# A change to a kernel

A Trainium2 kernel in Tile. Each change is traced through the code before it is run; then its result is given, and at the end why.

## The inputs

From the reference program:

~~~python
D_MODEL = 1024
BATCH = 1
SEQ = 128
DEPTH = 4
DEC_BATCH = 1
DEC_SEQ = 512
PAST_LEN = 256
GRID_W = 64
N_MIXERS = 4
N_HGRN = (DEPTH + 3) // 4
N_SCONV = (DEPTH + 2) // 4
N_RGLRU = (DEPTH + 1) // 4
N_MLA = DEPTH // 4
DEEPNORM_ALPHA = (2 * DEPTH) ** 0.25
DEEPNORM_BETA = (8 * DEPTH) ** -0.25
HG_HEADS = 8
HG_KDIM = 128
HG_VDIM = D_MODEL // HG_HEADS
HG_F = HG_HEADS * HG_KDIM
HG_V = HG_HEADS * HG_VDIM
HG_CHUNK = 32
SC_WIDTH = D_MODEL
SC_KERNEL = 3
RG_WIDTH = D_MODEL
RG_HEADS = 4
RG_BLOCK = RG_WIDTH // RG_HEADS
RG_KERNEL = 4
RG_C = 8.0
MLA_HEADS = 16
MLA_Q_RANK = 384
MLA_KV_RANK = 256
MLA_NOPE = 64
MLA_ROPE = 32
MLA_VDIM = 64
ROPE_BASE = 10000.0
Q_BLOCK = 128
kernel_name = 'hybrid_flow_backbone_step'
f32 = jnp.float32
~~~

The reference program's inputs, by name, type and shape:

~~~text
x_prompt: float32 [1, 128, 1024]
x_sample: float32 [1, 512, 1024]
state_hgrn: float32 [1, 1, 2, 8, 128, 128]
state_rglru: float32 [1, 1, 2, 1024]
cache_mla_ckv: float32 [1, 1, 256, 256]
cache_mla_kpe: float32 [1, 1, 256, 32]
c: float32 [1, 1024]
c_ctx: float32 [1024]
ada_w: float32 [4, 1024, 3072]
ada_b: float32 [4, 3072]
ln_g: float32 [4, 1024]
ln_b: float32 [4, 1024]
hg_w_in: float32 [1, 1024, 5120]
hg_lb_logits: float32 [2, 5, 1024]
hg_norm_g: float32 [1, 1024]
hg_w_out: float32 [1, 1024, 1024]
sc_w_in: float32 [1, 1024, 4096]
sc_conv_w: float32 [1, 3, 1024]
sc_conv_b: float32 [1, 1024]
sc_w_out: float32 [1, 1024, 1024]
rg_w_in: float32 [1, 1024, 2048]
rg_conv_w: float32 [1, 4, 1024]
rg_conv_b: float32 [1, 1024]
rg_w_gate: float32 [1, 2, 4, 256, 512]
rg_b_gate: float32 [1, 2, 4, 512]
rg_lambda: float32 [1, 2, 1024]
rg_w_out: float32 [1, 1024, 1024]
mla_w_in: float32 [1, 1024, 1696]
mla_q_norm: float32 [1, 384]
mla_kv_norm: float32 [1, 256]
mla_w_qb: float32 [1, 384, 1536]
mla_w_kvb: float32 [1, 256, 2048]
mla_w_out: float32 [1, 1024, 1024]
~~~

## The kernel

This version passes the check below. Parts that the changes do not touch are left out, as marked.

~~~python
import math
from contextlib import ExitStack
import numpy as np
import concourse.bass as bass
import concourse.tile as tile
from concourse import mybir
F32 = mybir.dt.float32
F32R = mybir.dt.float32r
U32 = mybir.dt.uint32
AF = mybir.ActivationFunctionType
ALU = mybir.AluOpType
AX = mybir.AxisListType
P = 128
D = 1024
KT = D // P
# ... lines 16 to 19 left out
SPL = (slice(0, 384), slice(384, T))
NT = T // P
HEADS = 8
# ... lines 23 to 39 left out
class Pair(list):
    pass
class Kernel:
    def __init__(self, ctx, tc, I, O, NL=4):
        self.ctx, self.tc, self.nc, self.I, self.O, self.NL = ctx, tc, tc.nc, I, O, NL
    def weights(self, items):
        self.wq = list(items)
        self.woff = [0]
        for parts in self.wq:
            self.woff.append(self.woff[-1] + sum(a * b for _, _, a, _, b in parts))
        self.wready = []
        self.wpos = 0
    def _prep(self):
# ... lines 53 to 56 left out
        n = sum(a * b for _, _, a, _, b in parts)
# ... lines 58 to 64 left out
        for _, _, a, _, b in parts:
# ... lines 66 to 70 left out
        self.wready.append((1, res))
    def _prep_pair(self):
# ... lines 73 to 106 left out
        self.wready.append((2, dict(a=part(wab, 0), b=part(wab, 1), d=part(wd, 0), s1=part(s13, 0), s3=part(s13, 1),
                                    s2=part(s24, 0), s4=part(s24, 1))))
    def pump(self, rate):
        self.credit += rate
        while self.adafin:
            self.adafin.pop(0)()
        while self.credit >= 1 and self.adaq:
            self.credit -= 1
            self.adaq.pop(0)()
        if not self.adaq:
            self.credit = 0
    def flush_ada(self):
        while self.adaq or self.adafin:
            (self.adafin or self.adaq).pop(0)()
    def next_w(self):
        self.pump(self.rate * (2 if self.wready and self.wready[0][0] == 2 else 1))
        while self.wpos < len(self.wq):
            have = sum(n for n, _ in self.wready)
            if isinstance(self.wq[self.wpos], Pair):
                if self.sw is None or have + 2 > NW:
                    break
                self._prep_pair()
            else:
                if have + 1 > NW - 1:
                    break
                self._prep()
        n, w = self.wready.pop(0)
        return w
    def split(self, out_h, out_l, src, he="act"):
        nc = self.nc
        if he == "act":
            nc.scalar.copy(out=out_h, in_=src)
        else:
            nc.vector.tensor_copy(out=out_h, in_=src)
        nc.vector.tensor_tensor(out=out_l, in0=src, in1=out_h.bitcast(F32), op=ALU.subtract)
    def mm3(self, ps, pairs, hook=None):
        nc = self.nc
        n = len(pairs)
        for i, (ah, al, bh, bl) in enumerate(pairs):
            if hook and i == hook[0]:
                hook[1]()
            nc.tensor.matmul(ps, lhsT=ah, rhs=bh, start=(i == 0), stop=False)
            nc.tensor.matmul(ps, lhsT=ah, rhs=bl, start=False, stop=False)
            nc.tensor.matmul(ps, lhsT=al, rhs=bh, start=False, stop=(i == n - 1))
    def mtile(self, nk=KT, xh=None, xl=None, halves=False):
        nc = self.nc
        xh = self.xh if xh is None else xh
        xl = self.xl if xl is None else xl
        wh, wl = self.next_w()
        if halves:
            ps = [self.psg.tile([P, 512], F32, name="psmh", tag="g") for _ in range(2)]
            out = [p[:, :HALF] for p in ps]
        else:
            ps = self.psmm.tile([P, 2, 512], F32, name="psmm", tag="mm")
# ... lines 161 to 166 stand in the diff
                                     start=(first and k == 0), stop=(last and k == nk - 1))
        return out
    def spair(self, pool, n):
        nc = self.nc
        w = self.next_w()
        N1, N2 = slice(HALF, T), slice(0, HALF)
        lo, hi = slice(0, 4), slice(4, KT)
        t = self.tops
        x = self.psmm.tile([P, 2, 512], F32, name="psx", tag="mm")[:, 0, :HALF]
        y, z = (self.psg.tile([P, 512], F32, name=f"ps{v}", tag="g")[:, :HALF] for v in "yz")
        def prod(ps, wk, b, first):
            (ah, al), (bh, bl) = w[wk], b
            for k in range(4):
                for u, v, st, en in ((ah, bh, True, False), (ah, bl, False, False), (al, bh, False, True)):
                    nc.tensor.matmul(ps, lhsT=u[:, k, :], rhs=v[:, k, :], start=(first and st and k == 0),
                                     stop=(en and k == 3), skip_group_check=True)
        def keep(ps, nm, tag=None):
            o = pool.tile([P, HALF], F32, name=nm, tag=tag or nm)
            with self.tc.high_priority():
                nc.scalar.copy(out=o, in_=ps)
            return o
        oa = pool.tile([P, T], F32, name=f"ca{n}", tag=f"ca{n}")
        ob = pool.tile([P, T], F32, name=f"cb{n}", tag="cb")
        prod(x, "a", [v[:, lo, N1] for v in (self.xh, self.xl)], True)
        p1 = keep(x, "p1")
        prod(y, "b", [v[:, hi, N1] for v in (self.xh, self.xl)], True)
        prod(x, "s2", t[2], False)
        u2 = keep(x, "u2")
        with self.tc.high_priority():
            nc.vector.tensor_tensor(out=oa[:, N1], in0=p1, in1=y, op=ALU.add)
        prod(z, "s1", t[1], True)
        p5 = keep(z, "p5")
        prod(x, "s3", t[3], False)
        u3 = keep(x, "u3", "p1")
        prod(z, "s4", [v[:, hi, N2] for v in (self.xh, self.xl)], False)
        with self.tc.high_priority():
            nc.vector.scalar_tensor_tensor(out=ob[:, N2], in0=u3, scalar=-1.0, in1=p5, op0=ALU.mult, op1=ALU.subtract)
            nc.vector.tensor_tensor(out=oa[:, N2], in0=u2, in1=z, op=ALU.add)
        prod(x, "d", t[4], False)
        with self.tc.high_priority():
            nc.scalar.mul(out=ob[:, N1], in_=x, mul=-1.0)
        return oa, ob
    def token_sums(self, pool):
        nc, o = self.nc, self.o
        N1, N2 = slice(HALF, T), slice(0, HALF)
        lo, hi = slice(0, 4), slice(4, KT)
# ... lines 213 to 225 left out
    def mpair(self):
        nc = self.nc
        ws = [self.next_w() for _ in range(2)]
        pss = []
        for c in SPL:
            ps = self.psmm.tile([P, 2, 512], F32, name="psmm", tag="mm")
            ps = ps[:, :, :c.stop - c.start]
            for n, (wh, wl) in enumerate(ws):
                hook = None
                if self.pend and n == 1:
                    hook, self.pend = (HOOK, self.pend), None
                self.mm3(ps[:, n, :], [(wh[:, k, :], wl[:, k, :], self.xh[:, k, c], self.xl[:, k, c])
                                       for k in range(KT)], hook)
            pss.append(ps)
# ... lines 240 to 243 left out
    def setup(self):
        nc, tc, ctx, I = self.nc, self.tc, self.ctx, self.I
        self.cp = ctx.enter_context(tc.tile_pool(name="cp", bufs=1))
# ... lines 247 to 249 left out
        self.psg = ctx.enter_context(tc.tile_pool(name="psg", bufs=4, space=bass.MemoryType.PSUM))
# ... lines 251 to 263 left out
        for l in range(4):
            m = cp.tile([P, 2, 2, KT], F32, name=f"mods{l}")
            self.mods.append(m)
        self.gate_dram = []
        for l in range(4):
            g = self.dp.tile([2, D], F32, name=f"gate_dram{l}")
            self.gate_dram.append(g)
        for s, nm in enumerate(("c", "c_ctx")):
            v = self.v(nm)
            th = cp.tile([P, KT], F32, name=f"cth{s}")
            nc.scalar.activation(out=th, in_=v, func=AF.Tanh, scale=0.5)
            nc.vector.tensor_scalar(out=th, in0=th, scalar1=0.5, scalar2=0.5, op0=ALU.mult, op1=ALU.add)
            nc.vector.tensor_tensor(out=self.csil[:, :, s], in0=th, in1=v, op=ALU.mult)
# ... lines 277 to 282 left out
    def ada_unit(self, l, c, u):
# ... lines 284 to 288 left out
        rows, cs = self.arows, slice(c * 256, (c + 1) * 256)
# ... lines 290 to 295 left out
        ps = self.psg.tile([P, 256], F32, name=f"psA{l}_{c}_{u}", tag="g")
        for k in (2 * u, 2 * u + 1):
            raw = self.rawp.tile([P, 1024], F32, name=f"araw{l}_{c}_{k}", tag="wraw")
            nc.sync.dma_start(out=raw, in_=self.I["ada_rest"][l, c, k])
            for j in range(4):
                nc.tensor.matmul(ps[32 * j:32 * j + 32, :], lhsT=self.csil[:, k, :], rhs=raw[:, j * 256:(j + 1) * 256],
                                 start=(k == 2 * u), stop=(k == 2 * u + 1), skip_group_check=True)
# ... lines 303 to 306 left out
        if c == 2:
            gd = self.gate_dram[l]
            for s in range(2):
                for j in range(4):
                    nc.sync.dma_start(out=gd[s:s + 1, j * 256:(j + 1) * 256], in_=rows[32 * j + s:32 * j + s + 1, cs])
            return
        self.adafin.append(lambda: self.ada_cols(l, c, rows))
    def ada_cols(self, l, c, rows):
        nc = self.nc
        pst = self.psg.tile([P, 2, P], F32, name=f"psT{l}_{c}", tag="g")
# ... lines 317 to 335 left out
    def load_bcast(self, l):
        nc, I = self.nc, self.I
        self.gateb = [self.bp.tile([P, D], F32, name=f"gateb{l}_{s}", tag=f"gateb{s}") for s in range(2)]
        for c in (slice(0, 256), slice(256, 512), slice(512, D)) if l == 1 else (slice(0, D),):
# ... lines 340 to 367 left out
    def outproj(self, l):
# ... lines 369 to 371 left out
        for i in (2, 3, 4, 0, 1) if last else () if l == 1 else range(NT):
            tok = slice(i * P, (i + 1) * P)
            self.split(oh[:, :, tok], ol[:, :, tok], o[:, :, tok])
        ctx = ExitStack()
        tp = ctx.enter_context(tc.tile_pool(name=f"op{l}", bufs=2, side="right"))
        pend = None
        stats = tp.tile([P, NT, 3, 6], F32, name=f"stats{l}", tag="stats", bufs=1)
        for q, (c0, cw) in enumerate(((0, 256), (256, 256), (512, 512))):
            if q < 2:
                ws = self.early[0] if last and q == 0 else [self.next_w() for _ in range(2)]
                kper = 4
            else:
                ws = [self.next_w() for _ in range(4)]
                kper = 2
            for i in range(NT):
                tok = slice(i * P, (i + 1) * P)
# ... lines 388 to 390 left out
                else:
                    ps = self.psg.tile([P, 512], F32, name=f"pso{l}_{q}_{i}", tag="g")
# ... lines 393 to 395 left out
                nc.vector.tensor_tensor(out=t1[:, :cw], in0=ps[:, :cw], in1=self.gateb[s][:, c0:c0 + cw],
                                        op=ALU.mult)
                if l == 1:
                    for v, op in ((self.lng, ALU.mult), (self.lnb, ALU.add)):
                        nc.vector.tensor_tensor(out=z[:, i, c0:c0 + cw], in0=z[:, i, c0:c0 + cw], in1=v[:, c0:c0 + cw],
                                                op=op)
                nc.vector.scalar_tensor_tensor(out=z[:, i, c0:c0 + cw], in0=z[:, i, c0:c0 + cw], scalar=ALPHA,
                                               in1=t1[:, :cw], op0=ALU.mult, op1=ALU.add)
                nc.vector.bn_stats(out=stats[:, i, q, :], in_=z[:, i, c0:c0 + cw])
                if q == 2:
                    if pend is not None:
                        pend()
                    pend = self.norm_tile(l, i, s, stats, tp, last)
        if pend is None:
            ctx.close()
            return
        def final():
            pend()
            ctx.close()
        self.pend = final
    def split_o(self, ks, tok):
        self.split(self.xh[:, ks, tok], self.xl[:, ks, tok], self.o[:, ks, tok])
    def norm_tile(self, l, i, s, stats, tp, last):
        nc, z = self.nc, self.z
        tok = slice(i * P, (i + 1) * P)
# ... lines 421 to 425 left out
        if last:
            for c in (slice(0, 512), slice(512, D)):
                nc.vector.scalar_tensor_tensor(out=z[:, i, c], in0=z[:, i, c], scalar=mv[:, 0:1], in1=self.lng[:, c],
                                               op0=ALU.subtract, op1=ALU.mult)
            for c in (slice(0, 512), slice(512, D)):
# ... lines 431 to 438 left out
        def rest():
            for j0 in range(0, KT, 4):
# ... lines 441 to 454 left out
                js = slice(j0, j0 + 4)
                self.split(self.xh[:, js, tok], self.xl[:, js, tok], h)
        return rest
    def silu2(self, pool, ps, nm, tags=None):
# ... lines 459 to 472 left out
    def start(self):
        nc, tc = self.nc, self.tc
        with ExitStack() as ctx:
            tp = ctx.enter_context(tc.tile_pool(name="st", bufs=2))
# ... lines 477 to 501 left out
            def part(q, u):
                raw = tp.tile([P, 2, 2, 256], F32, name=f"araw0_{q}_{u}", tag="araw", bufs=NA)
                nc.sync.dma_start(out=raw.rearrange("p k a n -> p (k a n)"), in_=self.I["ada_first"][4 * q + u])
                ps = acc[q % 2][:, q - q % 2, :]
                for k in range(2):
                    for j in range(4):
                        nc.tensor.matmul(ps[32 * j:32 * j + 32, :], lhsT=self.csil[:, 2 * u + k, :],
                                         rhs=raw[:, k, j // 2, (j % 2) * P:(j % 2) * P + P],
                                         start=(u == 0 and k == 0), stop=(u == 3 and k == 1), skip_group_check=True)
# ... lines 511 to 536 left out
    HG_ORDER = (("h", 0), ("h", 1), ("h", 2), ("g", 0), ("h", 3), ("g", 1), ("h", 4), ("g", 2), ("h", 5), ("g", 3),
                ("h", 6), ("g", 4), ("h", 7), ("g", 5), ("g", 6), ("g", 7))
    def hgrn(self):
        nc, tc, I = self.nc, self.tc, self.I
        with ExitStack() as ctx:
            gc = ctx.enter_context(tc.tile_pool(name="gc", bufs=1))
            g1 = ctx.enter_context(tc.tile_pool(name="g1", bufs=1))
            g2 = ctx.enter_context(tc.tile_pool(name="g2", bufs=2))
            gd = ctx.enter_context(tc.tile_pool(name="gd", bufs=2))
            m16 = gc.tile([P, 2, T], F32, name="m16")
            nc.gpsimd.memset(m16, 0.0)
            for w in range(2):
                nc.gpsimd.memset(m16[:, w, 15 * w::16], 1.0)
            mtri = gc.tile([P, 2, P], F32, name="mtri")
            nc.sync.dma_start(out=mtri, in_=I["mtri"])
            mb = gc.tile([P, 6, 40], F32, name="mb")
            nc.gpsimd.memset(mb, 0.0)
            for i, n in enumerate((2, 4, 8)):
                nc.gpsimd.memset(mb[:, i, 0::n], 1.0)
                nc.gpsimd.memset(mb[:, 3 + i, n - 1::n], 1.0)
            attm = []
            for d in range(2):
                a = gc.tile([P, T], F32, name=f"attm{d}")
                nc.vector.memset(a, 0.0)
                attm.append(a)
            ln64 = gc.tile([P, 1], F32, name="ln64")
            nc.vector.memset(ln64, 64 * math.log(2.0))
            lg = self.v("hg_lb_logits").rearrange("p (d l h) -> p d h l", d=2, l=5)
            mx = gc.tile([P, 2, HEADS], F32, name="lbmx")
            nc.vector.tensor_reduce(out=mx, in_=lg, axis=AX.X, op=ALU.max)
            ex = gc.tile([P, 2, HEADS, 5], F32, name="lbex")
            for l in range(5):
                nc.vector.tensor_tensor(out=ex[:, :, :, l], in0=lg[:, :, :, l], in1=mx, op=ALU.subtract)
            nc.scalar.activation(out=ex, in_=ex, func=AF.Exp)
            sm = gc.tile([P, 2, HEADS], F32, name="lbsm")
            nc.vector.tensor_reduce(out=sm, in_=ex, axis=AX.X, op=ALU.add)
            nc.vector.reciprocal(out=sm, in_=sm)
            lb = gc.tile([P, 2, HEADS], F32, name="lb")
            nc.vector.tensor_tensor(out=lb, in0=ex[:, :, :, 0], in1=sm, op=ALU.mult)
            c1 = gc.tile([P, 2, HEADS], F32, name="lbc1")
            nc.vector.tensor_scalar(out=c1, in0=lb, scalar1=-0.5, scalar2=0.5, op0=ALU.mult, op1=ALU.add)
            c0 = gc.tile([P, 2, HEADS], F32, name="lbc0")
            nc.vector.tensor_tensor(out=c0, in0=lb, in1=c1, op=ALU.add)
            nc1 = gc.tile([P, 2, HEADS], F32, name="lbnc1")
            nc.vector.tensor_scalar(out=nc1, in0=c1, scalar1=-1.0, scalar2=None, op0=ALU.mult)
# ... lines 582 to 591 stand in the diff
                            hh = 6 + n
                            sg = self.silu2h(g1, pss[hf][:, n], "silut")
                            oc = self.o[:, hh, SPL[hf]]
                            nc.vector.tensor_tensor(out=oc, in0=oc, in1=sg, op=ALU.mult)
                    break
                if kind == "g":
                    ps = self.mtile()
                    wait += 1
                    sg = self.silu2h(g1, ps, "silut")
                    nc.vector.tensor_tensor(out=self.hv(self.o[:, h, :]), in0=self.hv(self.o[:, h, :]), in1=sg, op=ALU.mult)
                    continue
                th = []
# ... lines 604 to 612 stand in the diff
                ps = self.mtile(halves=h == 0)
                qt = g1.tile([P, T], F32, name="qt", tag="silut")
                q = g2.tile([P, T], F32, name="q", tag="q")
                qs = 0.5 * P ** -0.5
                if h == 0:
                    parts = [(self.hv(qt)[:, n], self.hv(q)[:, n], ps[n]) for n in range(2)]
                else:
                    parts = [(self.hv(qt), self.hv(q), ps)]
                for a, _, p in parts:
                    nc.scalar.activation(out=a, in_=p, func=AF.Tanh, scale=0.5)
                nc.vector.tensor_scalar(out=qt, in0=qt, scalar1=qs, scalar2=qs, op0=ALU.mult, op1=ALU.add)
                for a, b, p in parts:
                    nc.vector.tensor_tensor(out=b, in0=a, in1=p, op=ALU.mult)
                if h % 2 == 0:
                    vt = g2.tile([P, NT, 256], F32, name="vt", tag="vt")
                    ws = [self.next_w() for _ in range(2)]
                    for i0 in range(0, NT, 2):
                        pv = self.psmm.tile([P, 2, 512], F32, name="pv", tag="mm")
                        n = min(2, NT - i0)
                        for i in range(n):
                            tok = slice((i0 + i) * P, (i0 + i + 1) * P)
                            self.mm3(pv[:, i, 0:256], [(self.xh[:, k, tok], self.xl[:, k, tok], ws[k // 4][0][:, k % 4, :],
# ... lines 635 to 641 stand in the diff
        NB = T // 16
        def b3(ap, a, b):
            return ap.rearrange("p (a b) -> p a b", a=a, b=b)
        qint, states = [], []
        psP = self.psg.tile([P, 2, P], F32, name="attP", tag="g")
        def half(ap, w):
            return ap.rearrange("p (n w b) -> p n w b", w=2, b=16)[:, :, w, :]
        def decays(d):
            f = gd.tile([P, T + 2], F32, name="f", tag="f")
            nc.gpsimd.memset(f[:, 0:1], 1.0)
            nc.gpsimd.memset(f[:, T + 1:T + 2], 1.0)
            fv = f[:, 1:T + 1]
            nc.scalar.activation(out=fv, in_=th[d], func=AF.Identity, scale=c1[:, d, h:h + 1], bias=c0[:, d, h:h + 1])
            k = gd.tile([P, T], F32, name="k", tag="k")
            nc.scalar.activation(out=k, in_=th[d], func=AF.Identity, scale=nc1[:, d, h:h + 1], bias=c1[:, d, h:h + 1])
            pre = gd.tile([P, T], F32, name="pre", tag="pre")
            nc.vector.tensor_tensor_scan(out=pre, data0=f[:, 0:T], data1=m16[:, 0, :], initial=1.0, op0=ALU.mult,
                                         op1=ALU.max)
            suf = gd.tile([P, T], F32, name="suf", tag="suf")
            nc.vector.tensor_tensor_scan(out=suf[:, ::-1], data0=f[:, 2:T + 2][:, ::-1], data1=m16[:, 1, ::-1],
                                         initial=1.0, op0=ALU.mult, op1=ALU.max)
            p, r = (pre, suf) if d == 0 else (suf, pre)
            nc.vector.tensor_tensor(out=p, in0=p, in1=fv, op=ALU.mult)
            return k, p, r
        def invert(d, k, p, r):
            er, la = (0, 1) if d == 0 else (1, 0)
            inv = gd.tile([P, T], F32, name="inv", tag="inv")
            nc.scalar.activation(out=half(inv, er), in_=half(r, er), func=AF.Ln, scale=2.0 ** 64)
            nc.scalar.activation(out=half(inv, la), in_=half(p, la), func=AF.Ln, scale=2.0 ** 64)
            return inv
        def direction(d, k, p, r, inv):
            er, la = (0, 1) if d == 0 else (1, 0)
            pb = b3(p, NB, 16)
            Tb = pb[:, :, 15] if d == 0 else pb[:, :, 0]
            tb = g1.tile([P, NB + 2], F32, name="tb", tag="tb", bufs=2)
            nc.vector.memset(tb, 1.0)
            nc.vector.tensor_copy(out=tb[:, 1:NB + 1], in_=Tb)
            B, S = [], []
            for n in range(3):
                x = g1.tile([P, NB], F32, name=f"B{n}", tag=f"B{n}", bufs=2)
                nc.vector.tensor_tensor_scan(out=x, data0=tb[:, 0:NB], data1=mb[:, n, :], initial=1.0, op0=ALU.mult,
                                             op1=ALU.max)
                B.append(x)
                x = g1.tile([P, NB], F32, name=f"S{n}", tag=f"S{n}", bufs=2)
                nc.vector.tensor_tensor_scan(out=x[:, ::-1], data0=tb[:, 2:NB + 2][:, ::-1], data1=mb[:, 3 + n, ::-1],
                                             initial=1.0, op0=ALU.mult, op1=ALU.max)
                S.append(x)
            if d == 1:
                B, S = S, B
            tt = g1.tile([P, NT], F32, name="tt", tag="tt", bufs=2)
# ... lines 692 to 694 left out
            kr = g1.tile([P, T], F32, name="kr", tag="kr", bufs=2)
            nc.vector.tensor_tensor(out=kr, in0=k, in1=r, op=ALU.mult)
            ku = g1.tile([P, T], F32, name="ku", tag="ku")
# ... lines 698 to 700 left out
            pst = self.psg.tile([P, 4, P], F32, name="pst", tag="g")
            for n, i in enumerate(tiles):
                nc.tensor.transpose(pst[:, n, :], ku[:, i * P:(i + 1) * P], self.ident)
            kt = g1.tile([P, 4, P], F32, name="kt", tag="kt", bufs=2)
            nc.scalar.copy(out=kt, in_=pst)
            yield
            psu = self.psg.tile([P, 4, P], F32, name="psu", tag="g")
            for n, i in enumerate(tiles):
                nc.tensor.matmul(psu[:, n, :], lhsT=kt[:, n, :], rhs=vt[:, i, :], start=True, stop=True)
            qp = gd.tile([P, T], F32, name="qp", tag="qp")
            nc.vector.tensor_tensor(out=qp, in0=q, in1=p, op=ALU.mult)
            qrel, krel = inv, k
            nc.vector.tensor_tensor(out=half(krel, la), in0=half(k, la), in1=half(inv, la), op=ALU.mult)
            nc.scalar.copy(out=half(krel, er), in_=half(kr, er))
            nc.vector.tensor_tensor(out=half(qrel, er), in0=half(q, er), in1=half(inv, er), op=ALU.mult)
            nc.scalar.copy(out=half(qrel, la), in_=half(qp, la))
            def sub4(ap, w, g):
                return ap.rearrange("p (n w g b) -> p n w g b", w=2, g=g, b=16)[:, :, w]
            ops = []
            for src, scl, n, g, w, nm in ((kr, S[1], 5, 4, er, "kh"), (qp, B[1], 5, 4, la, "qh"),
                                          (kr, S[0], 10, 2, er, "ka"), (qp, B[0], 10, 2, la, "qa")):
                o = g1.tile([P, T // 2], F32, name=nm, tag=nm)
                sc = scl.rearrange("p (n w g) -> p n w g", w=2, g=g)[:, :, w]
                nc.vector.tensor_tensor(out=o.rearrange("p (n g b) -> p n g b", g=g, b=16), in0=sub4(src, w, g),
                                        in1=sc.unsqueeze(3).to_broadcast([P, n, g, 16]), op=ALU.mult)
                ops.append(o)
            kh, qh, ka, qa = ops
            qi = g1.tile([P, TS_], F32, name=f"qi{d}", tag=f"qi{d}")
            nc.vector.tensor_tensor(out=b3(qi, 32, 16), in0=b3(qp[:, :TS_], 32, 16),
                                    in1=B[2][:, :32].unsqueeze(2).to_broadcast([P, 32, 16]), op=ALU.mult)
            qint.append(qi)
            s0 = g2.tile([P, P], F32, name=f"s0{d}", tag=f"s0{d}")
            nc.sync.dma_start(out=s0, in_=I["state_hgrn"][d, h])
            order = (0, 1, 2, 3) if d == 0 else (3, 2, 1, 0)
            st = {order[0]: s0}
            for a, b in zip(order[:3], order[1:]):
                s1 = g1.tile([P, P], F32, name=f"s{d}{b}", tag=f"s{d}{b}")
                nc.vector.scalar_tensor_tensor(out=s1, in0=st[a], scalar=tt[:, a:a + 1], in1=psu[:, tiles.index(a), :],
                                               op0=ALU.mult, op1=ALU.add)
                st[b] = s1
            states.append(st)
            fin = g2.tile([P, P], F32, name="fin", tag="fin")
            nc.scalar.copy(out=fin, in_=psu[:, 3, :])
            nc.sync.dma_start(out=self.O["new_state_hgrn"][d, h], in_=fin)
# ... lines 745 to 752 stand in the diff
                nc.tensor.matmul(ps[a:a + 64, b:b + 64], lhsT=kh[:, c], rhs=qh[:, c], start=True, stop=True,
                                 skip_group_check=True)
            for i, ps in enumerate(pss):
                for w in range(2):
                    a, b = (64 * w, 64 * w + 32) if d == 0 else (64 * w + 32, 64 * w)
                    c = slice(i * 64 + w * 32, i * 64 + w * 32 + 32)
                    nc.tensor.matmul(ps[a:a + 32, b:b + 32], lhsT=ka[:, c], rhs=qa[:, c], start=True, stop=True,
                                     skip_group_check=True, tile_position=(0, a))
            msk = mtri[:, d, :]
            nc.vector.copy_predicated(out=b3(attm[d][:, :TS_], 4, P), mask=msk.bitcast(U32).unsqueeze(1).to_broadcast([P, 4, P]),
                                      data=psS)
            nc.vector.copy_predicated(out=attm[d][:, TS_:], mask=msk.bitcast(U32), data=psP[:, d, :])
        dec = [decays(d) for d in range(2)]
        inv = [invert(d, *dec[d]) for d in range(2)]
# ... lines 767 to 775 stand in the diff
        pp = self.psg.tile([P, P], F32, name="pp", tag="g")
        for i in range(NT):
            c = slice(i * P, (i + 1) * P)
            dst = po[:, i, :] if i < 4 else pp
            nc.tensor.matmul(dst, lhsT=att[:, c], rhs=vt[:, i, :], start=True, stop=(i == 4), skip_group_check=True)
            for d in range(2) if i < 4 else ():
                nc.tensor.matmul(dst, lhsT=qint[d][:, c], rhs=states[d][i], start=False, stop=(d == 1),
                                 skip_group_check=True)
        sq = g1.tile([P, P], F32, name="sq", tag="sq")
        r5 = g1.tile([P, NT], F32, name="r5", tag="r5")
        for i in range(NT):
            nc.scalar.activation(out=sq, in_=po[:, i, :] if i < 4 else pp, func=AF.Square, accum_out=r5[:, i:i + 1])
        nc.gpsimd.tensor_scalar(out=r5, in0=r5, scalar1=1.0 / P, scalar2=1e-6, op0=ALU.mult, op1=ALU.add)
        nc.gpsimd.tensor_tensor(out=r5, in0=r5, in1=self.mhalf[:, :NT], op=ALU.pow)
        on = gd.tile([P, T], F32, name="on", tag="pre")
        nc.vector.tensor_tensor(out=b3(on[:, :TS_], 4, P), in0=po, in1=r5[:, :4].unsqueeze(2).to_broadcast([P, 4, P]),
                                op=ALU.mult)
        nc.vector.tensor_scalar(out=on[:, TS_:], in0=pp, scalar1=r5[:, 4:5], scalar2=None, op0=ALU.mult)
        def tail():
            pm = self.psg.tile([P, TS_], F32, name="pm", tag="g")
            pn = self.psg.tile([P, P], F32, name="pn", tag="g")
            for i in range(NT):
                nc.tensor.transpose(pm[:, i * P:(i + 1) * P] if i < 4 else pn, on[:, i * P:(i + 1) * P], self.ident)
            nc.scalar.activation(out=self.o[:, h, :TS_], in_=pm, func=AF.Copy, scale=hng[:, h:h + 1])
            nc.scalar.activation(out=self.o[:, h, TS_:], in_=pn, func=AF.Copy, scale=hng[:, h:h + 1])
        return tail
    def taps(self, y, x, offs, wv):
        nc = self.nc
        for off, w in zip(offs, wv):
            for a, b in ((0, TS_), (TS_, T)):
                ya, yb = (a, b - off) if off > 0 else (a - off, b)
                nc.vector.scalar_tensor_tensor(out=y[:, ya:yb], in0=x[:, ya + off:yb + off], scalar=w, in1=y[:, ya:yb],
                                               op0=ALU.mult, op1=ALU.add)
    def sconv(self):
        nc, tc = self.nc, self.tc
        with ExitStack() as ctx:
            sp = ctx.enter_context(tc.tile_pool(name="sp", bufs=1))
            self.sw = ctx.enter_context(tc.tile_pool(name="sw", bufs=2))
            for j in range(KT):
                self.rate = 0.0 if j == 0 else 0.45
                if j == 0:
                    cg = sp.tile([P, T], F32, name="ca0", tag="ca0")
                    p = cg
                    pss = self.mpair()
# ... lines 820 to 824 left out
                    tp = ctx.enter_context(tc.tile_pool(name="tp", bufs=1))
# ... lines 826 to 835 left out
                th = sp.tile([P, T], F32, name="th", tag="th")
                if j == 0:
# ... lines 838 to 842 left out
                    nc.scalar.activation(out=self.hv(th), in_=ps, func=AF.Tanh, scale=0.5)
                    nc.vector.scalar_tensor_tensor(out=self.hv(g), in0=self.hv(th), scalar=1.0, in1=ps, op0=ALU.add,
# ... lines 845 to 848 left out
                if j == KT - 1:
                    self.split_o(slice(0, 4), slice(0, HALF))
                bg, g = self.spair(sp, 1)
                if j == KT - 1:
                    self.split_o(slice(4, 7), slice(0, HALF))
                for c in (slice(0, HALF), slice(HALF, T)) if j == KT - 1 else (slice(0, T),):
                    nc.vector.tensor_tensor(out=bg[:, c], in0=zz[:, c], in1=bg[:, c], op=ALU.mult)
                    nc.scalar.activation(out=th[:, c], in_=g[:, c], func=AF.Tanh, scale=0.5)
                    nc.vector.scalar_tensor_tensor(out=g[:, c], in0=th[:, c], scalar=1.0, in1=g[:, c], op0=ALU.add,
# ... lines 858 to 860 left out
                    if j == KT - 1:
                        self.split_o(slice(7, 8), c)
                        if c.start == 0:
                            self.split_o(slice(0, 7), slice(HALF, T))
# ... lines 865 to 867 left out
    def rglru(self):
        nc, tc = self.nc, self.tc
        with ExitStack() as ctx:
            rc = ctx.enter_context(tc.tile_pool(name="rc", bufs=1))
            sp = ctx.enter_context(tc.tile_pool(name="rp", bufs=1))
# ... lines 873 to 942 left out
            def recur(r):
# ... lines 944 to 948 left out
                for d in range(2):
                    wh, wl = self.next_w()
                    for a in range(2):
                        for m, dst in ((a, tr), (2 + a, ti)):
                            ps = self.psmm.tile([P, 2, 512], F32, name="psmm", tag="mm")
                            for kk in range(2):
                                for w, x, st, en in ((wh, uh, True, False), (wh, ul, False, False), (wl, uh, False, True)):
                                    for hf in range(2):
                                        nc.tensor.matmul(ps[:, hf, :HALF], lhsT=w[:, kk, m * P:(m + 1) * P],
                                                         rhs=x[:, kk, hf * HALF:(hf + 1) * HALF], start=(st and kk == 0),
# ... lines 959 to 973 left out
                for a in range(2):
                    j = 2 * r + a
                    for d in range(2):
# ... lines 977 to 979 left out
                        for s, (lo, hi) in enumerate(((0, TS_), (TS_, T))):
                            sl = slice(lo, hi)
# ... lines 982 to 1028 left out
    def mla(self):
        nc, tc, I = self.nc, self.tc, self.I
        NK = T + 256
        scale = 96 ** -0.5
        with ExitStack() as ctx:
# ... lines 1034 to 1044 left out
            with ExitStack() as c2:
# ... lines 1046 to 1062 left out
                ws = [self.next_w() for _ in range(4)]
                pend = []
                def flush(n):
                    while len(pend) > n:
                        pend.pop(0)()
                for i in range(NT):
                    tok = slice(i * P, (i + 1) * P)
# ... lines 1070 to 1081 left out
                    pend.append(rest)
# ... lines 1083 to 1088 left out
                ws = [self.next_w() for _ in range(3)]
                for i in range(NT):
                    tok = slice(i * P, (i + 1) * P)
# ... lines 1092 to 1103 left out
                    pend.append(rest)
# ... lines 1105 to 1135 left out
    def attention(self, ctx, cqh, cql, ckh, ckl, kst, rope, NK):
        nc, tc = self.nc, self.tc
        a0 = ctx.enter_context(tc.tile_pool(name="a0", bufs=1))
        qops, kops = [], []
        for n in range(2):
            qops.append([[a0.tile([P, T], F32R, name=f"q{n}{m}{w}") for w in "hl"] for m in "AB"])
            kops.append([[a0.tile([P, NK], F32R, name=f"k{n}{m}{w}") for w in "hl"] for m in "AB"])
# ... lines 1143 to 1147 left out
        krows = (slice(64, 128), slice(0, 64))
        for i0, n, c0 in ((0, 4, 0), (4, 3, 512)):
# ... lines 1150 to 1152 left out
            for hp, rows in enumerate(krows):
                kh, kl = (x[rows, c0:c0 + n * P].rearrange("p (i n) -> p i n", n=P) for x in kops[0][hp])
# ... lines 1155 to 1160 left out
        ws = [self.next_w() for _ in range(2)]
        for i in range(NT):
            tok = slice(i * P, (i + 1) * P)
# ... lines 1164 to 1181 left out
            for hp in range(2):
                hs = slice(hp * 8, (hp + 1) * 8)
# ... lines 1184 to 1195 left out
        def proj(pr):
            qop, kop = qops[pr % 2], kops[pr % 2]
            w = {}
            def vpart(i0, n):
# ... lines 1200 to 1205 left out
                for i in range(n):
                    c = slice((i0 + i) * P, (i0 + i + 1) * P)
                    self.mm3(ps[:, i, :], [(ckh[:, k, c], ckl[:, k, c], wh[:, k, :], wl[:, k, :]) for k in range(2)])
                nc.scalar.copy(out=v4s[pr // 2][:, i0:i0 + n, :], in_=ps[:, :n, :])
            def kpart(c0, c1):
                if c0 == 0:
                    w["kq"] = self.next_w()
                wkh, wkl = w["kq"][:2]
                c = slice(c0, c1)
                ps = self.psg.tile([P, 512], F32, name="psk", tag="g")
                self.mm3(ps[:, :c1 - c0], [(wkh[:, k, :], wkl[:, k, :], ckh[:, k, c], ckl[:, k, c]) for k in range(2)])
                for hp, rows in ((0, slice(0, 64)), (1, slice(64, 128))):
                    nc.scalar.copy(out=kop[hp][0][rows, c], in_=ps[rows, :c1 - c0])
                    nc.vector.tensor_tensor(out=kop[hp][1][rows, c], in0=ps[rows, :c1 - c0],
                                            in1=kop[hp][0][rows, c].bitcast(F32), op=ALU.subtract)
            def qpart(hf):
                wqh, wql = w["kq"][2:]
                c = slice(hf * HALF, (hf + 1) * HALF)
                ps = self.psg.tile([P, 512], F32, name="psq", tag="g")
                self.mm3(ps[:, :HALF], [(wqh[:, k, :], wql[:, k, :], cqh[:, k, c], cql[:, k, c]) for k in range(3)])
                for hp, rows in ((0, slice(0, 64)), (1, slice(64, 128))):
# ... lines 1227 to 1229 left out
            def rpart(i0, n):
# ... lines 1231 to 1233 left out
                for hp, rows in ((0, slice(64, 96)), (1, slice(32, 64))):
# ... lines 1235 to 1245 left out
        for pr in range(8):
            for g in range(3):
                tiles = (2 * g, 2 * g + 1) if g < 2 else (4,)
                keys = (0, 1, 2, 3, 5, 6) if g < 2 else (4,)
                groups.append(dict(pr=pr, tiles=tiles, keys=keys, lat=g < 2))
# ... lines 1251 to 1258 left out
        def score(g, n, hp):
# ... lines 1260 to 1262 left out
            qc = slice(g["tiles"][n] * P, (g["tiles"][n] + 1) * P)
            nk = len(g["keys"]) * P
            ps = self.psmm.tile([P, 1024], F32, name="psS", tag="mm")
            (qh, ql), (kh, kl) = qops[g["pr"] % 2][hp], kops[g["pr"] % 2][hp]
            for a, b, off in (((0, 512, 0), (512, 768, 128)) if g["lat"] else ((0, 128, 512),)):
                c = slice(a + off, b + off)
# ... lines 1269 to 1275 left out
        def spread(g, n, hp, pe):
            if n == 0 and hp == 0:
                g["pt"] = []
                for m in range(2):
                    t = a1.tile([P, 6, 256] if g["lat"] else [P, 1, P], F32, name=f"pT{m}",
                                tag=f"pT{m}" if g["lat"] else f"pp{m}", bufs=2 if g["lat"] else 1)
                    g["pt"].append(t)
# ... lines 1283 to 1290 left out
        def values(g):
# ... lines 1292 to 1297 left out
            for kk, kt in enumerate(keys):
                for hp in range(2):
                    nc.tensor.matmul(po[hp * 64:(hp + 1) * 64, 0, :nq], lhsT=v4[:, kt, vc + hp * 64:vc + (hp + 1) * 64],
                                     rhs=g["pt"][hp][:, kk, :nq], start=(kk == 0), stop=(kk == len(keys) - 1),
                                     skip_group_check=True)
# ... lines 1303 to 1310 left out
        for idx, (g, n, hp) in enumerate(items + [(None, 0, 0)] * DEPTH):
            if g is not None:
# ... lines 1313 to 1317 left out
                prev.append((g, n, hp, score(g, n, hp)))
                if pieces:
                    pieces.pop(0)()
            if idx >= DEPTH:
                pg, pn, php, ppe = prev.pop(0)
                spread(pg, pn, php, ppe)
                pg["left"] -= 1
                if late:
                    lg = late.pop()
# ... lines 1327 to 1329 left out
                if not pg["left"]:
                    late.append(pg)
        for g in late:
            values(g)
        early()
    def early_out(self, kop, qop):
        nc = self.nc
        hl = []
        for t, k0, n in ((kop[0], 0, 3), (kop[1], 3, 3), (qop[0], 6, 2)):
            h, l = (x[:, 0:n * 256].rearrange("p (k n) -> p k n", k=n) for x in t)
            self.split(h, l, self.o[:, k0:k0 + n, 0:256])
            hl += [(h[:, k, :], l[:, k, :]) for k in range(n)]
        def product():
            ws = [self.next_w() for _ in range(2)]
            pss = []
            for i in range(2):
                tok = slice(i * P, (i + 1) * P)
                ps = self.psg.tile([P, 512], F32, name=f"psE{i}", tag="g")
                self.mm3(ps[:, :256], [(hl[k][0][:, tok], hl[k][1][:, tok], ws[k // 4][0][:, k % 4, :],
                                        ws[k // 4][1][:, k % 4, :]) for k in range(KT)])
                pss.append(ps)
            self.early = ws, pss
        return product
    def open_x(self):
        self.xctx = ExitStack()
        xp = self.xctx.enter_context(self.tc.tile_pool(name="xpool", bufs=1, side="right"))
        xh = xp.tile([P, KT, T], F32R, name="xh")
        xl = xp.tile([P, KT, T], F32R, name="xl")
        self.xh, self.xl = xh, xl
    def open_z(self):
        self.zp = self.zctx.enter_context(self.tc.tile_pool(name="zp", bufs=1, side="right"))
        z = self.zp.tile([P, NT, D], F32, name="z")
        self.z = z
    def close_x(self):
        self.xctx.close()
    def build(self):
        nc, tc, ctx = self.nc, self.tc, self.ctx
        self.setup()
        self.open_x()
        self.o = self.cp.tile([P, KT, T], F32, name="o")
        self.zdram = self.dp.tile([NT, P, D], F32, name="zdram")
        self.zctx = ExitStack()
        wlist = weight_list(self.NL)
# ... lines 1373 to 1379 stand in the diff
            if l == 0:
                self.adaq = self.ada_units(0, (2,)) + (self.ada_units(1) if self.NL > 1 else [])
            elif l + 1 < self.NL:
                self.adaq = self.ada_units(l + 1)
            self.rate = (0.45, 0.4, 0.6, 0.0)[l]
            if l == 0:
                self.hgrn()
                self.open_z()
                for i in range(NT):
                    nc.sync.dma_start(out=self.z[:, i, :], in_=self.I["x_sample"][i * P:(i + 1) * P, :] if i < 4
                                      else self.I["x_prompt"])
            elif l == 1:
                self.sconv()
                self.open_z()
            elif l == 2:
                self.rglru()
            else:
                self.actx.close()
                self.mla()
                for i in range(NT):
                    nc.sync.dma_start(out=self.z[:, i, :], in_=self.zdram[i])
            with ExitStack() as c2:
                self.bp = c2.enter_context(tc.tile_pool(name=f"bp{l}", bufs=1))
                self.load_bcast(l)
                if l + 1 < self.NL:
                    self.flush_ada()
                    self.coeffs(l + 1)
                self.outproj(l)
        self.zctx.close()
        self.close_x()
        self.actx.close()
def _blk(m, r0, nr, c0, nco):
    return (m, r0, nr, c0, nco)
def _out_list(m):
    return ([[_blk(m, 4 * kk, 4, c0, 256)] for c0 in (0, 256) for kk in range(2)]
            + [[_blk(m, 2 * kk, 2, 512, 512)] for kk in range(4)])
def weight_list(NL):
    it = []
    for kind, h in Kernel.HG_ORDER:
        if kind == "g":
            it.append([_blk("hg_w_in", 0, KT, 4096 + h * P, P)])
            continue
        it += [[_blk("hg_w_in", 0, KT, c0 + h * P, P)] for c0 in (1024, 2048, 0)]
        if h % 2 == 0:
            it += [[_blk("hg_w_in", 4 * kk, 4, 3072 + h * P, 256)] for kk in range(2)]
    it += _out_list("hg_w_out")
    if NL > 1:
        for j in range(KT):
            for n, (g0, g1) in enumerate(((1, 2), (0, 3))):
                c0, c1 = g0 * D + j * P, g1 * D + j * P
                if j == 0:
                    it += [[_blk("sc_w_in", 0, KT, c, P)] for c in (c0, c1)]
                else:
                    it.append(Pair([_blk("sc_w_in", 0, KT, c0, P), _blk("sc_w_in", 4, 4, c1, P),
                                    _blk("sc_w_in", 0, 4, c1, P)]))
# ... lines 1435 to 1442 left out
    if NL > 3:
# ... lines 1444 to 1447 left out
        for g in range(4):
            it.append([_blk("mla_w_kvb", 0, 2, 1024 + g * 256, 256)])
            for p in range(2):
                c = (2 * g + p) * P
                it.append([_blk("mla_w_kvb", 0, 2, c, P), _blk("mla_w_qb", 0, 3, c, P)])
        it += _out_list("mla_w_out")
    return it
def _consts():
# ... lines 1456 to 1458 left out
    c["mtri"] = np.ascontiguousarray(np.stack([i[:, None] <= i[None], i[:, None] >= i[None]], 1).astype(np.float32))
# ... lines 1460 to 1474 left out
def _arrays(inputs, NL=4):
# ... lines 1476 to 1484 left out
    a["wpack"] = np.concatenate([
        np.concatenate([w[m][r0 * P:(r0 + nr) * P, c0:c0 + nco].reshape(nr, P, nco).transpose(1, 0, 2).reshape(P, -1)
                        for m, r0, nr, c0, nco in parts], 1).reshape(-1) for parts in weight_list(NL)])
# ... lines 1488 to 1498 left out
    a["vecs"] = np.ascontiguousarray(np.concatenate([f[n].reshape(-1, P).T for n, _ in VEC], 1))
    a.update(_consts())
    return a
def make(inputs, NL=4):
# ... lines 1503 to 1508 left out
    for n, s, _ in _OUTS:
# ... lines 1510 to 1513 left out
def kernel(**inputs):
# ... lines 1515 to 1517 left out
    return tuple(r.results[0]["out_" + n].reshape(s) for n, _, s in _OUTS)
~~~

## The check

Each version is built for the chip and then run in the instruction-level simulator with its race detector on. The run must end, and the outputs must be finite and agree with the reference within bounds. A version can fail by a data race, a semaphore race, a deadlock, NaN or inf, wrong values, a read of memory that it has not written, or a refusal by the build. The simulator fills memory that was never written with NaN and refuses most reads of bytes that still belong to an earlier tile. Tile gives a tile its slot at its first write; tiles of one tag take their slots in the order in which the code first writes them, while other ready work may be reordered; a deadlock over slots is found when the kernel is built.

## Change 1, to the kernel above

~~~diff
--- before.py
+++ after.py
@@ -161,6 +161,9 @@
             out = ps = ps[:, :, :HALF]
             ps = [ps[:, hf, :] for hf in range(2)]
         for k in range(nk):
+            if self.hook and k == 3:
+                hook, self.hook = self.hook, None
+                hook()
             for w, x, first, last in ((wh, xh, True, False), (wh, xl, False, False), (wl, xh, False, True)):
                 for hf in range(2):
                     nc.tensor.matmul(ps[hf][:, :HALF], lhsT=w[:, k, :], rhs=x[:, k, hf * HALF:(hf + 1) * HALF],
@@ -582,10 +585,11 @@
             hng = gc.tile([P, HEADS], F32, name="hng")
             nc.vector.tensor_scalar(out=hng, in0=self.v("hg_norm_g"), scalar1=0.5, scalar2=None, op0=ALU.mult)
             self.hc = (c0, c1, nc1, hng, m16, mtri, mb, attm, ln64)
-            vt, tail, wait = None, None, 0
+            vt, wait = None, 0
+            tails = []
             for kind, h in self.HG_ORDER:
                 if (kind, h) == ("g", 6):
-                    self.pend = tail
+                    self.pend = tails.pop()
                     pss = self.mpair()
                     for hf in range(2):
                         for n in range(2):
@@ -604,9 +608,8 @@
                 for d in range(2):
                     ps = self.mtile()
                     wait += 1
-                    if tail and wait >= 2:
-                        tail()
-                        tail = None
+                    if tails and wait >= 2:
+                        tails.pop()()
                     t = g2.tile([P, T], F32, name=f"th{d}", tag=f"th{d}", bufs=1)
                     nc.scalar.activation(out=self.hv(t), in_=ps, func=AF.Tanh, scale=0.5)
                     th.append(t)
@@ -635,7 +638,8 @@
                                                         ws[k // 4][1][:, k % 4, :]) for k in range(KT)])
                         nc.scalar.copy(out=vt[:, i0:i0 + n, :], in_=pv[:, 0:n, 0:256])
                 wait = 0
-                tail = self.gla(h, th, q, vt[:, :, (h % 2) * P:(h % 2) * P + P], g1, g2, gd)
+                vh = vt[:, :, (h % 2) * P:(h % 2) * P + P]
+                self.hook = lambda h=h, th=th, q=q, vh=vh: tails.append(self.gla(h, th, q, vh, g1, g2, gd))
     def gla(self, h, th, q, vt, g1, g2, gd):
         nc, I = self.nc, self.I
         c0, c1, nc1, hng, m16, mtri, mb, attm, ln64 = self.hc
@@ -745,8 +749,10 @@
             psS = self.psg.tile([P, 4, P], F32, name="attS", tag="g")
             pss = [psS[:, i, :] if i < 4 else psP[:, d, :] for i in range(NT)]
             for i, ps in enumerate(pss):
-                c = slice(i * P, (i + 1) * P)
-                nc.tensor.matmul(ps, lhsT=krel[:, c], rhs=qrel[:, c], start=True, stop=True, skip_group_check=True)
+                for a in range(0, P, 32):
+                    c = slice(i * P + a, i * P + a + 32)
+                    nc.tensor.matmul(ps[a:a + 32, a:a + 32], lhsT=krel[:, c], rhs=qrel[:, c], start=True, stop=True,
+                                     skip_group_check=True, tile_position=(0, a))
             a, b = (0, 64) if d == 0 else (64, 0)
             for i, ps in enumerate(pss):
                 c = slice(i * 64, (i + 1) * 64)
@@ -767,9 +773,9 @@
         for d in range(2):
             nc.scalar.activation(out=inv[d], in_=inv[d], func=AF.Exp, scale=-1.0, bias=ln64[:, 0:1])
         stages = [direction(d, *dec[d], inv[d]) for d in range(2)]
-        for _ in range(2):
-            for st in stages:
-                next(st, None)
+        for st in stages:
+            for _ in st:
+                pass
         att = gd.tile([P, T], F32, name="att", tag="suf")
         nc.vector.tensor_tensor(out=att, in0=attm[0], in1=attm[1], op=ALU.add)
         po = self.psg.tile([P, 4, P], F32, name="po", tag="g")
@@ -1373,7 +1379,7 @@
         self.weights(wlist)
         self.credit, self.rate = -2.0, 0.0
         self.sw = None
-        self.pend = None
+        self.pend = self.hook = None
         self.adaq, self.adafin = [], []
         self.start()
         for l in range(self.NL):
~~~

### Trace

1. The diff, hunk by hunk.
- Hunk 1, `mtile`: at `k == 3` a pending `self.hook` is cleared and called, in the middle of the accumulation into `ps` (pool `psmm` tag "mm", or `psg` tag "g" when `halves`).
- Hunk 2, `hgrn`: `tail` becomes the list `tails`; at ("g", 6) `self.pend = tails.pop()`.
- Hunk 3: the tail of the previous head is called by `tails.pop()()` when `tails and wait >= 2`.
- Hunk 4: `gla(h)` is no longer called at the end of head h; it is stored in `self.hook` and traced inside the next `mtile`. Touches tags th0, th1 (bufs=1), q, vt, "g", and `self.o[:, h]`.
- Hunk 5: the 128×128 `krel`·`qrel` matmul becomes four 32×32 diagonal matmuls into `psS`/`psP`.
- Hunk 6: the two `direction` generators run one after the other instead of interleaved.
- Hunk 7: `self.hook = None` at start.

2. Does the Python control flow reach every tail? Order: h0, h1, h2, g0, h3, g1, ..., h7, g5, g6, g7.
- h0 ends: `wait = 0`, hook = gla(0). h1, d=0: `mtile` runs gla(0) at k=3, `tails` = [tail0], wait=1. d=1: wait=2, tail0 runs.
- h2: the same for gla(1) and tail1.
- g0: `mtile` runs gla(2), wait=1, then `self.o[:, 0, :]` is multiplied; tail0 was traced in h1. h3, d=0: wait=2, tail2 runs.
- Middle trip g3: runs gla(5), reads `o[:, 3]`, written by tail3 in h4.
- g5: runs gla(7), `tails` = [tail7]; `o[:, 5]` was written by tail5 in h6. g6: `tails.pop()` gives tail7, run by `mpair` at n=1. Tail6 ran in h7.
No pop meets an empty list, and each gate follows its tail.

3. Are the captured tiles still intact when gla runs late? `th` is bound by `th=th`, and `th = []` makes a new list per head. In h1, d=0, gla(0) is traced inside `mtile`, before `t = g2.tile(... tag=f"th{d}", bufs=1)` is written, so its reads of th0 and th1 precede the new writes. `q` and `vt` come from `g2` with bufs=2 and are rewritten only later in the head. The new th0 write waits for the ScalarE reads in `decays`, which depend on nothing after them. This closes.

4. Does the interleaving break the accumulation of `mtile`? The hook fires only in a `mtile` that follows a finished head, and `halves=h == 0` applies only to the q projection of h0, before any hook exists. So the open group is always in a `psmm` tile, 2 banks, while gla writes `psg` tiles in other banks. The Trainium skill, "PSUM — Partial Sum Buffer", states that a first matmul clears written-bits only in the bank holding its output, on the quadrants written. The group at k=3..7 keeps its bits.

5. Slots of tag "g" (bufs=4) under hunks 4 and 6. First writes in gla: pst0, psu0, psS0, psP, pst1, psu1, psS1, po, pp. `psP` lives from d=0 to the last `copy_predicated` of d=1. With psP held, three slots are left: pst1 can take pst0's once it is released (after `nc.scalar.copy(out=kt, in_=pst)`), psu1 can take that of psu0 or psS0, both read entirely within d=0. po and pp need two slots, free once d=1's readers finish. The tail's pm and pn come after `on` has read po and pp. gla takes no "mm" tile on the printed lines. The SBUF tags with one slot that both directions share (ku, kh, qh, ka, qa) are read within their own direction before the next writes them. No cycle forms.

6. Legality of the new matmuls. `lhsT=krel[:, c]` is [128, 32], `rhs=qrel[:, c]` is [128, 32], the output is partitions a..a+32, columns a..a+32, with `tile_position=(0, a)` for a = 0, 32, 64, 96. The Trainium skill, "TensorE: Matmul & The Clock Gate", requires the column position to equal the output's start partition and the row position to equal the operands' start partition, 0 here; both match. All four use row tile 0, so no two row tiles share a bank. Each has `start=True, stop=True`, so nothing accumulates.

7. Which bytes of each 128×128 block are now written? Earlier the full matmul wrote all 16 of the 32×32 sub-blocks. Label them (row quadrant, column quadrant).
- New diagonal: (0,0), (1,1), (2,2), (3,3).
- 64×64 matmul, d=0: `ps[0:64, 64:128]` = (0,2), (0,3), (1,2), (1,3). d=1: `ps[64:128, 0:64]`.
- 32×32 matmuls, d=0: w=0 gives (0,1), w=1 gives (2,3). d=1: (1,0), (3,2).
That is 4+4+2 = 10 sub-blocks. For d=0 the six below the diagonal, (1,0), (2,0), (2,1), (3,0), (3,1), (3,2), have no writer; for d=1 the six above it have none.

8. Are the values that are kept still right? `mtri[:, 0]` is `i[:, None] <= i[None]`, true on and above the diagonal, which lies inside the ten written sub-blocks; d=1 mirrors it. A diagonal sub-block equals the matching part of the old full product. `attm` was set to 0 once and its masked-out elements are never written. The selected values are unchanged.

9. Who reads the unwritten sub-blocks? `nc.vector.copy_predicated(out=b3(attm[d][:, :TS_], 4, P), mask=..., data=psS)` names all of `psS`, [128, 4, 128], as its data operand, and the second call names all of `psP[:, d, :]`. The mask decides which elements are stored; the access pattern covers every partition and column. First trip, gla(0), d=0: partitions 32..127, columns 0..31 of `psS[:, 0, :]` are read, and no instruction has written them under the name attS. The four "g" slots have had earlier tenants, among them the two `psmh` tiles of h0's q projection, pst0 and psu0 of this same gla, and any `psA` tiles from `pump`. Which slot `psS` receives is the allocator's choice, but only four exist; if psS0 lands in an unused one, pst1, psu1, psS1 and psP cannot all do so, and by gla(1) every slot has been used. In a reused slot the unwritten bytes still belong to the earlier tile, and the simulator refuses such a read. No memset of `psS` or `psP` stands in the printed lines, and lines 745 to 766 are printed in full through the diff.

10. Could it show as NaN instead? In a never-used slot the unwritten bytes hold NaN, but they sit where the mask is false and do not reach `attm`. So no NaN gets into `attm` this way.

11. Weighing. Steps 2 to 6 close: ordering, slots, accumulation and legality hold. Step 9 does not: the removed full matmul was the only writer of six sub-blocks per block, and `copy_predicated` reads them on every schedule, no later than the first heads. The only way through is a simulator that counts only mask-selected elements as read, which the Trainium skill does not say. The forecast is a refused read of PSUM bytes that still belong to an earlier tile, at the `copy_predicated` of `psS` in `gla`.

Verdict before the run: it reads memory that it has not written, or goes out of bounds (chance of passing: 10 in 100).

### Result

The version read memory that it had not written, or went out of bounds.

~~~text
RuntimeError: Attempt to read data for psum tensor attS_893 (id: 19) accessed memory that's potentially conflicting with
  - psmh_581 (line 157, 
~~~

## Trying a fix

Step 9 found it: `attS_893` is `psS`, read whole by `copy_predicated`; `psmh_581`, line 157, is the earlier tenant from `mtile`. The message is cut after that. A repair must narrow the reads of `psS` and `psP` to written sub-blocks, which keeps the small matmuls.

~~~diff
--- before.py
+++ after.py
@@ -766,7 +766,12 @@
                                      skip_group_check=True, tile_position=(0, a))
             msk = mtri[:, d, :]
-            nc.vector.copy_predicated(out=b3(attm[d][:, :TS_], 4, P), mask=msk.bitcast(U32).unsqueeze(1).to_broadcast([P, 4, P]),
-                                      data=psS)
-            nc.vector.copy_predicated(out=attm[d][:, TS_:], mask=msk.bitcast(U32), data=psP[:, d, :])
+            for a in range(0, P, 32):
+                r = slice(a, a + 32)
+                lo, hi = (a, P) if d == 0 else (0, a + 32)
+                mq = msk[r, lo:hi].bitcast(U32)
+                nc.vector.copy_predicated(out=b3(attm[d][:, :TS_], 4, P)[r, :, lo:hi],
+                                          mask=mq.unsqueeze(1).to_broadcast([32, 4, hi - lo]),
+                                          data=psS[r, :, lo:hi])
+                nc.vector.copy_predicated(out=attm[d][r, TS_ + lo:TS_ + hi], mask=mq, data=psP[r, d, lo:hi])
         dec = [decays(d) for d in range(2)]
         inv = [invert(d, *dec[d]) for d in range(2)]
~~~

For d=0 the rows from a read columns a to 128, and for d=1 columns 0 to a+32: exactly the ten written sub-blocks, in `psS` and `psP` alike. They cover every true mask element, and `attm` stays zero elsewhere. No tile or slot is added. The copies rise from two to eight per direction; the remaining risks are sliced views with a broadcast mask and a second fault from the late `gla`, which the trace found sound. Chance of passing: 85 in 100.

The patched version passed the check.

The run confirms that every element `copy_predicated` now reads in `psS` and `psP` was written first, and that no further fault shows under this check; the patched version was not run on a chip. The patch removes the refused reads and gives up no part of the change, at the price of six more copies per direction. The values stored in `attm` are the same with and without it, so it satisfies the check and does not mend a wrong result. "A repair must narrow the reads" is too strong: writing the six missing sub-blocks would also serve.

## Why change 1 failed

The deciding rule comes from the stated check: most reads of bytes that still belong to an earlier tile are refused, and the result shows that a read of masked-out data elements by `copy_predicated` is among them. The same full reads of `psS` and `psP` stand in the passing kernel, where the full matmul wrote every byte first.

By the code, the six sub-blocks lie where `mtri` is false and are not stored in `attm`, so only the checker objects; no run on a chip is shown.

The trace in hindsight. The forecast was right, by the real cause; steps 7 and 9 decided it, and both hold. The result settles step 11's doubt: the simulator counts masked-out elements as read. It also settles step 9's open slot question in favour of a `psmh` tenant. The pass of the patched version bears out the conclusion of steps 3 to 6 under this check, since it keeps the late `gla`, the sequential directions and the 32×32 diagonal matmuls.

Steps 5 and 9 rested partly on left-out lines: the lines of `direction` defining `tiles`, and `pump`'s `psA` tiles, whose timing depends on unprinted `ada_units`. Step 8 assumed that the unprinted `i` in `_consts` is a plain index. The trace named no second fault, and none showed.

To carry over. When one full matmul into a PSUM tile is replaced by sub-block matmuls, list the sub-blocks written and compare them with the whole access pattern of each reader, including the data operand of a `copy_predicated` whose mask discards the rest.
